# A change to a kernel

A Trainium2 kernel in raw Bass. Each change is traced through the code before it is run; then its result is given, and at the end why.

## The inputs

From the reference program:

~~~python
D_MODEL = 1024
BATCH = 1
SEQ = 256
DEPTH = 2
N_MIXERS = 2
N_ATTN_LAYERS = (DEPTH + 1) // 2
N_HGRN_LAYERS = DEPTH // 2
ATT_HEADS = 16
ATT_HEAD_DIM = 64
ATT_KV_HEADS = 2
Q_LORA_RANK = 256
IDX_HEADS = 8
IDX_DIM = 128
INDEX_TOPK = 256
Q_BLOCK = 128
ATT_KV_DIM = ATT_KV_HEADS * ATT_HEAD_DIM
ATT_IN_DIM = Q_LORA_RANK + 2 * ATT_KV_DIM + IDX_DIM + IDX_HEADS
HGRN_EXPAND = 128
HGRN_HEADS = D_MODEL // HGRN_EXPAND
HGRN_F_DIM = HGRN_HEADS * HGRN_EXPAND
HGRN_V_DIM = D_MODEL // HGRN_HEADS
HGRN_CHUNK = 64
HGRN_IN_DIM = 2 * HGRN_F_DIM + D_MODEL + D_MODEL
D_FF = -(-8 * D_MODEL // (3 * 256)) * 256
ROPE_THETA = 500000.0
ATT_ROT_DIM = ATT_HEAD_DIM // 4
IDX_ROT_DIM = IDX_DIM // 4
DEEPNORM_ALPHA = (2 * DEPTH) ** 0.25
DEEPNORM_BETA = (8 * DEPTH) ** -0.25
LN_EPS = 1e-5
RMS_EPS = 1e-6
DEPTH_2 = 1
CHUNK = 64
GLA_HEADS = 4
GLA_DK = 128
GLA_DV = 256
GLA_LOWRANK = 16
GLA_GATE_TEMP = 16.0
MLA_HEADS = 8
MLA_Q_LORA = 384
MLA_KV_LORA = 256
MLA_NOPE = 128
def setup_inputs(seed=0):
    out = dict(first_inputs(seed))
    for name, value in second_inputs(seed + 1).items():
        if name != "x":
            out[name + "_2"] = value
    return out
def setup_inputs(seed=0):
    import zlib
    import numpy as np
    out = dict(_drawn_inputs(seed))
    spreads = {}
    factors = {'att_g_cq': 7.5,
     'att_g_ik': 7.673,
     'att_b_ik': 8.0,
     'hgrn_g_norm': 7.647,
     'gla_norm_2': 27.536,
     'q_norm_2': 8.0,
     'kv_norm_2': 8.0,
     'b_gate_2': 8.0,
     'post_mix_norm_2': 3.307,
     'pre_ffn_norm_2': 3.423,
     'post_ffn_norm_2': 17.106,
     'b_a2_2': 3.976}
    for name, (base, spread) in spreads.items():
        noise = np.random.default_rng([zlib.crc32(name.encode()), seed]).standard_normal(out[name].shape)
        drawn = base * np.exp(spread * noise) if base else spread * noise
        out[name] = __import__('jax').numpy.asarray(drawn.astype(out[name].dtype))
    for name, factor in factors.items():
        out[name] = (out[name] * factor).astype(out[name].dtype)
    return out
~~~

## The kernel

This version passes the check below. Parts that the changes do not touch are left out, as marked.

~~~python
import math
import numpy as np
import concourse.bass as bass
from concourse import mybir
from contextlib import ExitStack
F32 = mybir.dt.float32
F32R = mybir.dt.float32r
BF16 = mybir.dt.bfloat16
I32 = mybir.dt.int32
ALU = mybir.AluOpType
ACT = mybir.ActivationFunctionType
AX = mybir.AxisListType
T = 256
D = 1024
P = 128
# ... lines 16 to 27 left out
CH = 64
NCH = T // CH
LEVELS = [128, 64, 32, 16, 8, 4, 2, 1]
MASKED = [0] + LEVELS[2:]
# ... lines 32 to 41 left out
        self.sem, self.n, self.read = sem, 0, {}
    def up(self, k=1):
        self.n += k
        return k
    def now(self):
        return self.n
    def due(self, engine, k=1):
        self.read[id(engine)] = self.read.get(id(engine), 0) + k
        return self.read[id(engine)]
# ... lines 51 to 132 left out
def build(nc, A, out, marks):
    ctx = ExitStack()
    with ctx:
# ... lines 136 to 153 left out
        lmask = sb("lmask", [P, len(MASKED), CH], BF16)
# ... lines 155 to 202 left out
        row_i, col_i, xor_i = (cut(13312 + j * CH, CH).bitcast(I32) for j in range(3))
        row_f, col_f, apart, far, ge = (*(cut(13504 + j * CH, CH) for j in range(4)), cut(13760, 6, CH))
# ... lines 205 to 208 left out
        masked_a = cut(15360, 2, len(MASKED) * CH)
        at_h = cut(16256, 2, 3, P)
# ... lines 211 to 228 left out
        ps = ctx.enter_context(nc.psum_tensor("ps", [P, 8, 512], F32))
# ... lines 230 to 235 left out
        def signals(names):
            return [Signal(sem(n)) for n in names.split()]
        consts, reduced, xt_ps, xt_done, xh_done, x_ready, nh_done, nx_ready = signals(
            "consts reduced xt_ps xt_done xh_done x_ready nh_done nx_ready")
        gains_in = sem("gains_in")
        y0_ps, var_ready, rs_ready, xn_ready, x2_ready, h2_ready = signals(
            "y0_ps var_ready rs_ready xn_ready x2_ready h2_ready")
        gu_ps, tp_ps, hh_done, v0_ps = signals("gu_ps tp_ps hh_done v0_ps")
        numbers, trig_done, reduced_t, trig_t_done = signals("numbers trig_done reduced_t trig_t_done")
        (first_lo,) = signals("first_lo")
        cqh_done, sq_done, ss_ps, rs_cq, iq_ps, iq_done, q_ps, q1_rot, q1_done, kr_done, kis_ready, k_rot = signals(
            "cqh_done sq_done ss_ps rs_cq iq_ps iq_done q_ps q1_rot q1_done kr_done kis_ready k_rot")
        kd_ps, kpad_done, score_ps, scored = signals("kd_ps kpad_done score_ps scored")
        ki_var, ki_rstd, cq_ready, kd_ready, kt_ps, kt_ready = signals(
            "ki_var ki_rstd cq_ready kd_ready kt_ps kt_ready")
        iq_rot, iqt_ps, iqt_done, ix_ps, relu_done, q_copied, taken, best = signals(
            "iq_rot iqt_ps iqt_done ix_ps relu_done q_copied taken best")
        q_rot, qt_ps, qt_done, sel_done = signals("q_rot qt_ps qt_done sel_done")
        lg_ps, lg_free, nmx_ready, p_ready, pn_ready, pt_ps, pts_done, ot_ps, oh_done = signals(
            "lg_ps lg_free nmx_ready p_ready pn_ready pt_ps pts_done ot_ps oh_done")
# ... lines 256 to 263 stand in the diff
        lat_scaled, kx_done, lat_ps, m_a, m_d = signals("lat_scaled kx_done lat_ps m_a m_d")
        FIRST = dict(marks)
        t_wo, t_ffn0, t_hi, t_hx, t_hwo, t_ffn1 = (FIRST[k] for k in ("wo", "ffn0", "hi", "hx", "hwo", "ffn1"))
        t_rest, t_gv, t_gq, t_gk, t_gg, t_gate, t_gwo, t_uq, t_ukv, t_mwo, t_out, t_ffn2 = (FIRST[k] for k in (
            "rest", "gv", "gq", "gk", "gg", "gate", "gwo", "uq", "ukv", "mwo", "out", "ffn2"))
# ... lines 269 to 281 left out
        def hi(act, n):
            act.wait_ge(stage_in[ring(n)], come[n])
            part = slice(0, TW if n else KD * IW)
            nc.scalar.activation(wh[:, ring(n), part], stage[:, ring(n), part], ACT.Copy).then_inc(hi_done, 1)
# ... lines 286 to 290 left out
        def hi_until(act, n):
            while his[0] <= min(n, len(tiles) - 1):
                hi(act, his[0])
                his[0] += 1
        V = nc.vector
# ... lines 296 to 334 left out
        def rows_t(pe, n, t, bank, k_hi, k_lo, start, stop, src=None, halves=(0, 1)):
            low_ready(pe, n)
            s, x = ring(n), slice(t * P, (t + 1) * P)
            high, low = src or (xh, xl)
            for c in halves:
                for k in range(2):
                    o = k * D + c * 512
                    last = mm3(ps[:, bank + c, :], (high[:, k_hi + k, x], low[:, k_lo + k, x]),
                               (wh[:, s, o:o + 512], wl[:, s, o:o + 512]), start and k == 0, stop and k == 1, skip=True)
            return last
        def setup_pool(pool):
# ... lines 346 to 352 left out
            nc.gpsimd.memset(restart[:, 0:T:CH], 0.0)
            nc.gpsimd.memset(mbias[:], 0.0).then_inc(pool_step.sem, pool_step.up())
            pool.wait_ge(pool_step.sem, pool_step.now())
            nc.gpsimd.memset(mbias[0:CH, CH:P], -BIG)
            nc.gpsimd.memset(mbias[0:CH, 2 * P + CH:3 * P], -BIG)
# ... lines 358 to 364 left out
        def setup_pool2(pool):
            nc.gpsimd.iota(row_i, [[0, CH]], base=0, channel_multiplier=1)
            nc.gpsimd.iota(col_i, [[1, CH]], base=0, channel_multiplier=0).then_inc(numbers.sem, numbers.up())
# ... lines 368 to 384 left out
        def step(dve, ins):
            ins.then_inc(dve_step.sem, dve_step.up())
            dve.wait_ge(dve_step.sem, dve_step.now())
        def reduce_angles(dve, x, n, y, width):
            for c in range(2):
                cols = slice(c * width, (c + 1) * width)
                last = V.tensor_scalar(n[:, cols], x[:, cols], 1 / (2 * math.pi), 0.0 if c else 0.25, ALU.mult, ALU.add)
            step(dve, last)
            step(dve, V.tensor_scalar(n, n, MAGIC, MAGIC, ALU.add, ALU.subtract))
            for part in TURN:
                step(dve, V.scalar_tensor_tensor(out=y if part is TURN[-1] else x, in0=n, scalar=-part, in1=x,
                                                 op0=ALU.mult, op1=ALU.add))
            step(dve, V.tensor_scalar(y[:, 0:width], y[:, 0:width], math.pi / 2, None, ALU.add))
# ... lines 398 to 403 left out
        def setup_dve(dve):
# ... lines 405 to 410 left out
            step(dve, V.tensor_copy(f24, pos_i))
            for t in range(2):
                last = V.tensor_scalar(ang24[:, 0, t * 24:(t + 1) * 24], inv24, f24[:, t:t + 1], None, ALU.mult)
            step(dve, last)
            step(dve, V.tensor_copy(ang24[:, 1, :], ang24[:, 0, :]))
# ... lines 416 to 418 left out
        def setup_dve2(dve):
            l0, l1, top = gt[:, 16:24], gt[:, 24:32], lb_x[:, 16:24]
            step(dve, V.tensor_tensor(top, l0, l1, ALU.max))
# ... lines 422 to 424 left out
            step(dve, V.tensor_copy(trig_t[:, 1, :], pos_t))
            step(dve, V.tensor_scalar(trig_t[:, 0, :], trig_t[:, 1, :], inv_t, None, ALU.mult))
            step(dve, V.tensor_copy(trig_t[:, 1, :], trig_t[:, 0, :]))
# ... lines 428 to 436 left out
            for x in (apart, row_f):
                V.tensor_scalar(far, x, float(CH), float(-CH), ALU.is_ge, ALU.mult).then_inc(dve_step.sem, dve_step.up())
                dve.wait_ge(dve_step.sem, dve_step.now())
                V.tensor_tensor(x, x, far, ALU.add).then_inc(dve_step.sem, dve_step.up())
# ... lines 441 to 455 left out
            V.tensor_tensor(top, lb_x[:, 0:8], lb_x[:, 8:16], ALU.add).then_inc(dve_step.sem, dve_step.up())
# ... lines 457 to 463 left out
            V.tensor_tensor(lb, lb_x[:, 0:8], lb_x[:, 8:16], ALU.add).then_inc(dve_step.sem, dve_step.up())
# ... lines 465 to 467 left out
            V.tensor_scalar(one_lb, lb, -1.0, 1.0, ALU.mult, ALU.add).then_inc(dve_step.sem, dve_step.up())
# ... lines 469 to 474 left out
        def setup_x_act(act):
# ... lines 476 to 478 left out
            for c in range(4):
                nc.scalar.activation(two(xh, c), two(x_raw, c), ACT.Copy).then_inc(xh_done.sem, xh_done.up())
        def x_lo(dve, c, src):
            dve.wait_ge(xh_done.sem, xh_done.due(dve))
            V.tensor_tensor(two(xl, c), two(src, c), two(xh, c).bitcast(F32), ALU.subtract
            ).then_inc(x_ready.sem, x_ready.up())
        def rope(engine, step, done, scratch, x, cs, heads, half):
# ... lines 486 to 491 left out
            engine.tensor_tensor(m[3], lo_, sin, ALU.mult).then_inc(step.sem, step.up())
            engine.wait_ge(step.sem, step.now())
            engine.tensor_tensor(lo_, m[0], m[1], ALU.subtract)
            engine.tensor_tensor(up, m[2], m[3], ALU.add).then_inc(done.sem, done.up())
            engine.wait_ge(done.sem, done.now())
        def rope_ps(dve, done, x, cos, sin, half, to, m_ps, m_sb, scale=None):
# ... lines 498 to 505 left out
            step(dve, times(m_sb[1], lo_, sin))
            V.tensor_tensor(to[..., 0:half], m_ps[0], m_sb[0], ALU.subtract)
            V.tensor_tensor(to[..., half:2 * half], m_ps[1], m_sb[1], ALU.add).then_inc(done.sem, done.up())
# ... lines 509 to 517 left out
        def dsa_pe(pe):
            pe.wait_ge(consts.sem, consts.due(pe, 2))
            keep_warm(7, 14)
            for t in range(2):
                x = slice(t * P, (t + 1) * P)
                for k in range(KD):
                    if t == 0 and k == 0:
                        pe.wait_ge(first_lo.sem, 1)
                    if t == 0 and k % 2 == 0:
                        pe.wait_ge(x_ready.sem, x_ready.due(pe))
# ... lines 528 to 620 left out
            pe.wait_ge(x_ready.sem, x_ready.due(pe, 2))
            for j in range(4):
                last = rows_t(pe, t_wo + j, 0, 4, 2 * j, 2 * j, j == 0, j == 3)
            last.then_inc(y0_ps.sem, y0_ps.up())
            for j in range(4):
                rows_t(pe, t_wo + j, 1, 6, 2 * j, 2 * j, j == 0, j == 3).then_inc(used, 1)
                if j == 2:
                    flip_pe(pe, 0, 4, x_res)
        def attend_pe(pe, pairs, logits, weighted):
            def value(i):
                pe.wait_ge(pts_done.sem, pts_done.due(pe))
                if i >= 2:
                    pe.wait_ge(x_ready.sem, x_ready.due(pe))
# ... lines 634 to 654 left out
        def attend_act(act, pairs, scale, outputs):
# ... lines 656 to 666 left out
            for i in range(pairs):
                act.wait_ge(pt_ps.sem, pt_ps.due(act))
                nc.scalar.activation(pts[:, i % 2, :, :], ps[:, 4:6, 0:3 * P], ACT.Copy
# ... lines 670 to 677 left out
        def attend_dve(dve, pairs, scale, bias, outputs):
            def masked(i):
# ... lines 680 to 683 left out
                V.tensor_tensor(x, ps[:, 2 * (i % 2):2 * (i % 2) + 2, 0:3 * P],
                                bias.unsqueeze(1).to_broadcast([P, 2, 3 * P]), ALU.add
# ... lines 686 to 689 left out
                V.tensor_reduce(mx[:, :, 0], x[:, :, 0:P], AX.X, ALU.max)
                V.tensor_reduce(mx[:, :, 1], x[:, :, P:3 * P], AX.X, ALU.max
# ... lines 692 to 720 left out
        def dsa_act(act):
# ... lines 722 to 729 left out
            hi_until(act, 3)
            act.wait_ge(used, 2)
            act.wait_ge(c_in, 16)
            for k in range(2):
                last = nc.scalar.activation(hh[:, 20 + k, :], bank2(0)[:, k, :], ACT.Copy, scale=gt[:, 44 + k:45 + k])
# ... lines 735 to 737 left out
            hi_until(act, 4)
# ... lines 739 to 744 left out
            def index_plain(t):
                act.wait_ge(iq_rot.sem, iq_rot.due(act))
                nc.scalar.activation(iq[:, t, :].rearrange("p (h f) -> p h f", h=IH)[:, :, 2 * IROT:],
                                     heads_of(4 + 2 * t, P)[:, :, 2 * IROT:], ACT.Copy, scale=small[:, 4 + t:5 + t]
                ).then_inc(iq_done.sem, iq_done.up())
            def index_turned(t):
                act.wait_ge(iqt_ps.sem, iqt_ps.due(act))
                for b in range(2):
                    nc.scalar.activation(iqt[:, 4 * b:4 * b + 4, t * P:(t + 1) * P], bank4(4 + 2 * t + b), ACT.Copy
# ... lines 754 to 757 left out
            hi_until(act, 5)
            index_turned(1)
            hi_until(act, 6)
# ... lines 761 to 767 left out
            hi_until(act, 7)
            act.wait_ge(used, 4)
            nc.scalar.activation(kr, bank2(2), ACT.Copy).then_inc(kr_done.sem, kr_done.up())
            act.wait_ge(q_ps.sem, q_ps.due(act))
            for c in range(2):
                last = nc.scalar.activation(q[:, 0, c * 512:(c + 1) * 512], ps[:, 1 + 2 * c, :], ACT.Copy,
# ... lines 774 to 776 left out
            for t in range(2):
                for gr in range(KVH):
                    nc.scalar.activation(kd[:, t, gr, :, :],
                                         kr[:, t, gr * HD:(gr + 1) * HD].unsqueeze(1).to_broadcast([P, 2, HD]), ACT.Copy
                    ).then_inc(kd_ready.sem, kd_ready.up())
            hi_until(act, 8)
            act.wait_ge(q1_rot.sem, q1_rot.due(act))
            nc.scalar.activation(q[:, 1, :].rearrange("p (h f) -> p h f", h=HEADS)[:, :, 2 * ROT:],
                                 heads_of(6, HD)[:, :, 2 * ROT:], ACT.Copy, scale=small[:, 5:6]
            ).then_inc(q1_done.sem, q1_done.up())
            act.wait_ge(kd_ps.sem, kd_ps.due(act))
            for e in range(2):
                last = nc.scalar.activation(kpad[e * HD:(e + 1) * HD, :, e, :], bank2(2)[e * HD:(e + 1) * HD, :, :], ACT.Copy)
            last.then_inc(kpad_done.sem, kpad_done.up())
            for c in range(4):
                act.wait_ge(qt_ps.sem, qt_ps.due(act))
                nc.scalar.activation(two(qt, c), bank2(4 + c), ACT.Copy).then_inc(qt_done.sem, qt_done.up())
            hi_until(act, 10)
            def outputs(i):
                nc.scalar.activation(xh[:, i, :], ps[:, 6 + i % 2, 0:T], ACT.Copy
                ).then_inc(oh_done.sem, oh_done.up())
            attend_act(act, HEADS // 2, HD ** -0.5, outputs)
        def dsa_dve(dve):
# ... lines 800 to 803 left out
            step(dve, last)
# ... lines 805 to 812 left out
            step(dve, last)
            step(dve, V.tensor_tensor(ki, ki, kg[:, 0:1, :].to_broadcast([P, 2, P]), ALU.mult))
            step(dve, V.tensor_tensor(ki, ki, kg[:, 1:2, :].to_broadcast([P, 2, P]), ALU.add))
# ... lines 816 to 842 left out
            step(dve, last)
            dve.wait_ge(kt_ps.sem, kt_ps.due(dve))
            V.tensor_copy(kit, ps[:, 3, P:3 * P]).then_inc(kt_ready.sem, kt_ready.up())
            halves = ((0, P), (P, 3 * P))
            done = [None, None]
            def best_eight(ts):
                found = {}
                for t in ts:
                    if done[t]:
                        dve.wait_ge(taken.sem, done[t])
                    V.max(top8[:, t, :], score[:, halves[t][0]:halves[t][1]]).then_inc(best.sem, best.up())
                    found[t] = best.now()
                for t in ts:
                    x = score[:, halves[t][0]:halves[t][1]]
# ... lines 857 to 881 left out
            step(dve, V.tensor_scalar(mask, score, TAKEN, -BIG, ALU.not_equal, ALU.mult))
# ... lines 883 to 887 left out
            def outputs(i):
                V.tensor_tensor(xl[:, i, :], ps[:, 6 + i % 2, 0:T], xh[:, i, :].bitcast(F32), ALU.subtract
                ).then_inc(x_ready.sem, x_ready.up())
            attend_dve(dve, HEADS // 2, HD ** -0.5, sbias[:], outputs)
        def dsa_pool(pool):
# ... lines 893 to 904 left out
            gp.tensor_tensor(up, m[2], m[3], ALU.add).then_inc(k_rot.sem, k_rot.up())
# ... lines 906 to 923 left out
        def flip_act(act, t, bank):
            for b in range(2):
                act.wait_ge(xt_ps.sem, xt_ps.due(act))
                nc.scalar.activation(xh[:, 4 * b:4 * b + 4, t * P:(t + 1) * P], bank4(bank + b), ACT.Copy
                ).then_inc(xh_done.sem, xh_done.up())
        def flip_dve(dve, t, bank):
            for b in range(2):
# ... lines 931 to 933 left out
                ).then_inc(x_ready.sem, x_ready.up())
# ... lines 935 to 953 left out
        def layer_norm_dve(dve, t, bank, g, b_, gains, done):
            y = ps[:, bank:bank + 2, :]
            V.scalar_tensor_tensor(out=y, in0=wide(x_res[:, t, :]), scalar=ALPHA, in1=y, op0=ALU.mult, op1=ALU.add
# ... lines 957 to 966 left out
            for b in range(2):
                c = slice(b * 512, (b + 1) * 512)
                V.scalar_tensor_tensor(out=x_res[:, t, c], in0=ps[:, bank + b, :], scalar=root_of(t),
                                       in1=gain[b_][:, c], op0=ALU.mult, op1=ALU.add).then_inc(done.sem, done.up())
        def rms_add_dve(dve, t, bank, g, gains, done):
# ... lines 972 to 974 left out
            V.scalar_tensor_tensor(out=var_of(t), in0=mean_of(t), scalar=mean_of(t), in1=var_of(t),
                                   op0=ALU.mult, op1=ALU.add).then_inc(var_ready.sem, var_ready.up())
# ... lines 977 to 981 left out
            for b in range(2):
                x = x_res[:, t, b * 512:(b + 1) * 512]
                V.scalar_tensor_tensor(out=x, in0=ps[:, bank + b, :], scalar=root_of(t), in1=x,
                                       op0=ALU.mult, op1=ALU.add).then_inc(done.sem, done.up())
        def pre_act(act, t, bank):
# ... lines 987 to 996 left out
            for b in range(2):
                nc.scalar.activation(ps[:, bank + b, :], x_res[:, t, b * 512:(b + 1) * 512], ACT.Copy,
# ... lines 999 to 1013 left out
        def ffn_pe(pe, base, G, TP, flip, src=None, after=None):
# ... lines 1015 to 1024 left out
            def turn(p):
                pe.wait_ge(h_mul.sem, mul + 2 * p + 2)
                if p >= 2:
                    pe.wait_ge(h_ready.sem, ready + p - 1)
                for f in range(2):
                    for t in range(2):
                        o = (2 * f + t) * P
                        last = nc.tensor.transpose(ps[:, TP + p % 2, o:o + P], hp[:, p % 2, t, f * P:(f + 1) * P], ident[:])
                last.then_inc(tp_ps.sem, tp_ps.up())
            for i in range(4):
                if i < 2:
                    pe.wait_ge(x_ready.sem, x_ready.due(pe))
# ... lines 1037 to 1046 left out
            for i in range(4):
                if i < 2:
                    pe.wait_ge(x_ready.sem, x_ready.due(pe))
                product(base + i, 1).then_inc(used, 1)
                if i == 2:
                    turn(0)
            for p in range(2, PAIRS):
# ... lines 1054 to 1060 left out
                turn(p - 1)
            def down(j, t, halves=(0, 1)):
                pe.wait_ge(h_ready.sem, ready + j + 1)
                return rows_t(pe, base + NF + j, t, G + 2 - 2 * t, 2 * j, 2 * j, j == 0, j == PAIRS - 1, (hh, hl), halves)
            for j in range(PAIRS - 4):
# ... lines 1066 to 1071 left out
                if j == 0:
                    turn(PAIRS - 1)
# ... lines 1074 to 1087 left out
        def ffn_act(act, base, TP, G):
            nc.scalar.preload_act_table(ACT.Silu)
            mul = h_mul.seen(act)
            def round_up(p):
                act.wait_ge(tp_ps.sem, tp_ps.due(act))
                nc.scalar.activation(hh[:, 2 * p:2 * p + 2, :], bank2(TP + p % 2), ACT.Copy
                ).then_inc(hh_done.sem, hh_done.up())
            for p in range(PAIRS):
                n = base + 2 * p
                for t in range(2):
# ... lines 1098 to 1105 left out
                    hi_until(act, n + 5 + t)
# ... lines 1107 to 1111 left out
        def ffn_dve(dve, base, TP, G):
# ... lines 1113 to 1122 left out
                    V.tensor_tensor(hp[:, p % 2, t, :], silu_g[:, p % 2, t, :], ps[:, pair_bank(G, p, t), 256:512], ALU.mult
                    ).then_inc(h_mul.sem, h_mul.up())
                if p >= 1:
                    low(p - 1)
            low(PAIRS - 1)
# ... lines 1128 to 1136 stand in the diff
                    pe.wait_ge(x_ready.sem, x_ready.due(pe))
                last = rows_t(pe, t_hi + j, 0, 4, 2 * j, 2 * j, j == 0, j == 3)
                if j == 2:
                    flip_pe(pe, 1, 0, x_res)
            last.then_inc(v0_ps.sem, v0_ps.up())
            for j in range(4):
                if j < 2:
                    pe.wait_ge(x_ready.sem, x_ready.due(pe))
                rows_t(pe, t_hi + j, 1, 6, 2 * j, 2 * j, j == 0, j == 3).then_inc(used, 1)
            def f_tile(j):
                if j:
                    pe.wait_ge(grown.sem, 7 * (j - 1) + 1)
# ... lines 1149 to 1158 left out
            def scores(h):
                if h == 6:
                    pe.wait_ge(grown.sem, 22)
                    pe.wait_ge(x_done.sem, 7)
                j, e = h // 2, h % 2
                qs = [lev[:, l * LEV + e * T:l * LEV + (e + 1) * T] for l in range(8)]
                ks = [lev[:, l * LEV + (2 + e) * T:l * LEV + (3 + e) * T] for l in range(8)]
                def chunks(column, k_, q_):
                    for c in range(NCH):
# ... lines 1168 to 1174 stand in the diff
                for l in range(1, 6):
                    pe.wait_ge(grown.sem, 7 * j + l)
                    pe.wait_ge(carried.sem, 7 * j + l)
                    chunks(6 - l, ks[l], qs[l])
                pe.wait_ge(grown.sem, 7 * j + 6)
                pe.wait_ge(carried.sem, 7 * j + 6)
                pe.wait_ge(cross_ready.sem, h)
                for i in range(2):
                    c = 2 * i * CH
                    mm(ps[0:CH, 7, P + i * CH:P + (i + 1) * CH], ks[6][:, c:c + CH], qs[6][:, c + CH:c + 2 * CH], start=True, stop=True)
                pe.wait_ge(grown.sem, 7 * j + 7)
                pe.wait_ge(carried.sem, 7 * j + 7)
                mm(ps[:, 7, 0:P], ks[7][:, 0:P], qs[7][:, P:T], start=True, stop=True).then_inc(levels_ps.sem, levels_ps.up())
            def values(h):
                pe.wait_ge(at_ready.sem, h + 1)
                pe.wait_ge(cross_ready.sem, h + 1)
                j, e = h // 2, h % 2
                if e == 0:
                    pe.wait_ge(normed.sem, j)
                else:
                    pe.wait_ge(squared.sem, h)
                o_ = [ps[:, 6, e * T + t * P:e * T + (t + 1) * P] for t in range(2)]
                val = [hv[:, t, h * P:(h + 1) * P] for t in range(2)]
                mm(o_[0], at_h[:, e, 0, :], val[0], start=True, stop=True)
                mm(o_[1], at_h[:, e, 2, :], val[0], start=True, stop=False)
                mm(o_[1], at_h[:, e, 1, :], val[1], start=False, stop=True).then_inc(av_ps.sem, av_ps.up())
            def turn(j):
                pe.wait_ge(normed.sem, j + 1)
                for e in range(2):
                    for t in range(2):
# ... lines 1205 to 1212 stand in the diff
            pe.wait_ge(hg_v.sem, 4)
            for j in range(2):
                f_tile(j + 1)
                scores(2 * j)
                if j:
                    values(2 * j - 1)
                x_tile(2 * j + 3)
                scores(2 * j + 1)
                values(2 * j)
                x_tile(2 * j + 4)
            f_tile(3)
            scores(4)
# ... lines 1225 to 1249 stand in the diff
                out_rows(j, 1).then_inc(used, 1)
                if j == 2:
                    flip_pe(pe, 0, 4, x_res)
        def grow(l, d):
# ... lines 1254 to 1259 left out
            at = 2 * T - (2 * T >> (l - 1)) if l else 0
            return ps[:, 3 if l else 0, at:at + (2 * T >> l)]
        def hgrn_act(act):
            act.wait_ge(reduced_t.sem, reduced_t.due(act))
# ... lines 1264 to 1270 stand in the diff
                nc.scalar.activation(to, to, ACT.Ln, bias=1.0).then_inc(act_step.sem, act_step.up())
                act.wait_ge(act_step.sem, act_step.now())
                nc.scalar.activation(to, to, ACT.Exp, scale=-1.0).then_inc(done.sem, done.up())
            def f_gate(j):
# ... lines 1275 to 1283 left out
            def carries(j):
                for l in range(1, 8):
                    d = 1 << (l - 1)
                    if l == 1:
                        act.wait_ge(based.sem, j + 1)
                    else:
                        act.wait_ge(grown.sem, 7 * j + l - 1)
                        act.wait_ge(carried.sem, carried.now())
                    nc.scalar.activation(carry(l, d), carry(l - 1, d), ACT.Copy).then_inc(carried.sem, carried.up())
            def crossing(h):
                act.wait_ge(levels_ps.sem, h + 1)
# ... lines 1295 to 1300 stand in the diff
                    at = h % 4 * 2 + t
                    ins = nc.scalar.activation(o_sq[:, h % 2 * 2 + t, :], ps[:, 6, h % 2 * T + t * P:h % 2 * T + (t + 1) * P],
                                               ACT.Square, accum_out=small[:, at:at + 1])
                ins.then_inc(squared.sem, squared.up())
            def roots(j):
# ... lines 1306 to 1312 left out
            def uppers(j):
                act.wait_ge(xt_ps.sem, xt_ps.due(act))
                nc.scalar.activation(two(xh, j), bank2(TURNED[j]), ACT.Copy, scale=gt[:, 43:44]
                ).then_inc(xh_done.sem, xh_done.up())
# ... lines 1317 to 1321 left out
            for j in range(2):
                f_gate(j + 1)
                crossing(2 * j)
                if j:
                    squares(2 * j - 1)
# ... lines 1327 to 1329 left out
                squares(2 * j)
                carries(j + 1)
                x_gate(2 * j + 4)
            f_gate(3)
            crossing(4)
            squares(3)
            roots(1)
# ... lines 1337 to 1353 stand in the diff
        def hgrn_dve(dve):
            V.memset(at_h, 0.0).then_inc(dve_step.sem, dve_step.up())
            for t in range(2):
                if t == 0:
                    dve.wait_ge(v0_ps.sem, v0_ps.due(dve))
                else:
                    dve.wait_ge(used, t_hi + 4)
                for c in range(2):
                    V.tensor_copy(hv[:, t, c * 512:(c + 1) * 512], ps[:, 4 + 2 * t + c, :]).then_inc(hg_v.sem, hg_v.up())
# ... lines 1363 to 1369 stand in the diff
                kind, j = HX_X[n]
                dve.wait_ge(x_sig.sem, n + 1)
                to = hq[:, j % 3, :] if kind == "q" else hgate[:, j, :, :].rearrange("p t c -> p (t c)")
                V.tensor_tensor(to, ps[:, 1 + n % 2, :], sig[:, n % 2, :], ALU.mult).then_inc(x_done.sem, x_done.up())
            def growth(j):
                dve.wait_ge(levels_ps.sem, 2 * j)
                dve.wait_ge(x_done.sem, HX_X.index(("q", j)) + 1)
                V.tensor_scalar(lev[:, 2 * T:4 * T], ps[:, 0, :], -1.0, 1.0, ALU.mult, ALU.add)
                V.tensor_tensor(lev[:, 0:2 * T], hq[:, j % 3, :], ps[:, 0, :], ALU.mult).then_inc(based.sem, based.up())
                dve.wait_ge(based.sem, based.now())
                for l in range(1, 8):
                    d = 1 << (l - 1)
                    if l > 1:
                        dve.wait_ge(grown.sem, grown.now())
                        dve.wait_ge(carried.sem, 7 * j + l - 1)
                    n = 2 * T // (2 * d)
                    by = total(l - 1).rearrange("p (n a) -> p a n", a=2).unsqueeze(3).to_broadcast([P, 2, n, d])
                    V.tensor_tensor(grow(l, d), grow(l - 1, d), by, ALU.mult).then_inc(grown.sem, grown.up())
            def mask(h):
                dve.wait_ge(levels_ps.sem, h + 1)
                b = level_bank(h)
                V.tensor_tensor(masked_a, ps[:, b:b + 2, 0:len(MASKED) * CH],
                                lmask[:, :, :].rearrange("p l t -> p (l t)").unsqueeze(1).to_broadcast(
# ... lines 1393 to 1402 stand in the diff
                for e in range(2):
                    for t in range(2):
                        x = hgate[:, j, t, e * P:(e + 1) * P]
                        at = 16 + j % 2 * 4 + 2 * e + t
                        ins = V.scalar_tensor_tensor(out=x, in0=ps[:, 6, e * T + t * P:e * T + (t + 1) * P],
                                                     scalar=small[:, at:at + 1], in1=x, op0=ALU.mult, op1=ALU.mult)
                ins.then_inc(normed.sem, normed.up())
            def lowers(j):
                dve.wait_ge(xh_done.sem, xh_done.due(dve))
                V.scalar_tensor_tensor(out=two(xl, j), in0=bank2(TURNED[j]), scalar=gt[:, 43:44], in1=two(xh, j).bitcast(F32),
                                       op0=ALU.mult, op1=ALU.subtract).then_inc(x_ready.sem, x_ready.up())
            totals(0)
            x_product(0)
            growth(0)
            x_product(1)
            x_product(2)
            for j in range(2):
                if j:
                    place(2 * j - 1)
                mask(2 * j)
                place(2 * j)
                totals(j + 1)
                if j:
                    norm(j - 1)
                x_product(2 * j + 3)
                growth(j + 1)
                mask(2 * j + 1)
                x_product(2 * j + 4)
# ... lines 1431 to 1451 stand in the diff
                hi_until(act, first + 5 + 2 * t)
                root_act(act, t, which)
                if t:
                    hi_until(act, first + 8)
                if double:
                    pre_act(act, t, banks[t])
                if t == 0:
                    hi_until(act, first + 6)
# ... lines 1460 to 1471 left out
        def gla_pe(pe, flip):
            def head(o, t, done=False):
                return tile_b(pe, t_rest + o, [(t, 0, ps[:, o, t * T:(t + 1) * T])], done=done,
                              fresh=None if o else (x_ready, 4))
# ... lines 1476 to 1510 left out
            def scores(h):
                b = ps[:, 4 + h % 2, :]
                k_ = kdec[:, h, :]
                mm(b[0:CH, 0:T], k_[:, 0:CH], gqh[:, 0, h, :], start=True, stop=True)
                mm(b[CH:P, CH:T], k_[:, CH:P], gqh[:, 1, h, CH:T], start=True, stop=True)
                mm(b[0:CH, T:T + P], k_[:, P:P + CH], gqh[:, 2, h, P:T], start=True, stop=True)
                mm(b[CH:P, T + CH:T + P], k_[:, P + CH:T], gq[:, h, P + CH:T], start=True, stop=True).then_inc(ga_ps.sem, ga_ps.up())
            def values(h):
                pe.wait_ge(ga_at.sem, ga_at.due(pe))
                for j in range(2):
                    o_ = ps[:, 6 + h % 2, j * T:(j + 1) * T]
                    c = h * GV + j * P
                    mm(o_[:, 0:P], gv[:, 0, c:c + P], at_g[:, h % 2, 0:P], start=True, stop=True)
                    mm(o_[:, P:T], gv[:, 0, c:c + P], at_g[:, h % 2, P:T], start=True, stop=False)
                    last = mm(o_[:, P:T], gv[:, 1, c:c + P], at_g[:, h % 2, T:T + P], start=False, stop=True)
                last.then_inc(go_ps.sem, go_ps.up())
# ... lines 1527 to 1534 left out
            for h in range(GH):
                scores(h)
# ... lines 1537 to 1540 left out
                values(h)
# ... lines 1542 to 1559 left out
        def gla_act(act):
            for o in range(GATES_AT):
                n = t_rest + o
                hi_until(act, n + 4)
# ... lines 1564 to 1575 left out
                if j < 2:
                    nc.scalar.activation(gq[:, 2 * j:2 * j + 2, :], b, ACT.Copy, scale=GK ** -0.5
                    ).then_inc(b2_a.sem, b2_a.up())
                elif j < 4:
                    nc.scalar.activation(gk[:, 2 * j - 4:2 * j - 2, :], b, ACT.Copy).then_inc(b2_a.sem, b2_a.up())
# ... lines 1581 to 1593 left out
            def gate(j):
                hi_until(act, t_gate + j + 4)
# ... lines 1596 to 1607 left out
            def squares(h):
                act.wait_ge(go_ps.sem, go_ps.due(act))
                nc.scalar.activation(g_sq[:, h % 2, :], ps[:, 6 + h % 2, :], ACT.Square
                ).then_inc(go_sq.sem, go_sq.up())
# ... lines 1612 to 1618 left out
            def uppers(h):
                act.wait_ge(xt_done.sem, xt_done.due(act))
                nc.scalar.activation(two(xh, h), two(sg, h), ACT.Copy).then_inc(nh_done.sem, nh_done.up())
            for h in range(GH):
# ... lines 1623 to 1626 left out
                squares(h)
                if h < 2:
                    sigmoid(h)
            for h in range(GH - 1):
                uppers(h)
            roots(GH - 1)
            uppers(GH - 1)
            hi_until(act, t_gwo + 4)
            sigmoid(2)
            sigmoid(3)
        def gla_dve(dve):
# ... lines 1638 to 1658 left out
            for h in range(GH):
                V.tensor_tensor_scan(gb[:, h, :], restart[:], z[:, h * T:(h + 1) * T], 0.0, ALU.mult, ALU.add
                ).then_inc(dve_step.sem, dve_step.up())
                dve.wait_ge(dve_step.sem, dve_step.now())
            ends = gb[:, :, CH - 1:T:CH]
            V.tensor_copy(fl[:, :, 0:3], ends[:, :, 1:4]).then_inc(dve_step.sem, dve_step.up())
            V.tensor_tensor(fl[:, :, 3:5], ends[:, :, 1:3], ends[:, :, 2:4], ALU.add
            ).then_inc(dve_step.sem, dve_step.up())
            dve.wait_ge(dve_step.sem, dve_step.now())
            V.tensor_tensor(fl[:, :, 5:6], fl[:, :, 3:4], ends[:, :, 3:4], ALU.add
            ).then_inc(dve_step.sem, dve_step.up())
            by_chunk = flat(gb).rearrange("p (c t) -> p c t", t=CH)
            V.tensor_tensor(flat(kdec).rearrange("p (c t) -> p c t", t=CH),
                            by_chunk[:, :, CH - 1:CH].to_broadcast([P, GH * NCH, CH]), by_chunk, ALU.subtract
# ... lines 1673 to 1676 left out
            for c0 in range(3):
                V.tensor_copy(gqh[:, c0, :, c0 * CH:(c0 + 1) * CH], gq[:, :, c0 * CH:(c0 + 1) * CH]
                ).then_inc(dve_step.sem, dve_step.up())
                for c in range(c0 + 1, NCH):
                    f = {(0, 1): 0, (1, 2): 1, (2, 3): 2, (0, 2): 3, (1, 3): 4, (0, 3): 5}[c0, c]
                    V.tensor_tensor(gqh[:, c0, :, c * CH:(c + 1) * CH], gq[:, :, c * CH:(c + 1) * CH],
                                    fl[:, :, f:f + 1].to_broadcast([P, GH, CH]), ALU.mult
                    ).then_inc(dve_step.sem, dve_step.up())
            V.memset(at_g, 0.0).then_inc(gqh_done.sem, gqh_done.up())
            def weights(h):
                dve.wait_ge(ga_ps.sem, ga_ps.due(dve))
                b, x = ps[:, 4 + h % 2, :], at_g[:, h % 2, :]
                V.tensor_copy(x[0:CH, :], b[0:CH, 0:3 * P]).then_inc(dve_step.sem, dve_step.up())
                V.tensor_copy(x[CH:P, CH:T], b[CH:P, CH:T]).then_inc(dve_step.sem, dve_step.up())
                V.tensor_copy(x[CH:P, T + CH:T + P], b[CH:P, T + CH:T + P]).then_inc(ga_at.sem, ga_at.up())
            weights(0)
            for h in range(GH):
# ... lines 1694 to 1700 left out
                for j in range(2):
                    ins = V.scalar_tensor_tensor(out=sg[:, 2 * h + j, :], in0=y[:, j, :], scalar=gt[:, 36 + j:37 + j],
# ... lines 1703 to 1724 left out
        def mla_pe(pe):
            pe.wait_ge(x_ready.sem, x_ready.due(pe))
# ... lines 1727 to 1768 left out
            pe.wait_ge(x_ready.sem, x_ready.due(pe, 2))
            for j in range(4):
                tile_a(pe, t_mwo + j, 4 + j)
            for j in range(4):
                pe.wait_ge(x_ready.sem, x_ready.due(pe))
                last = rows_t(pe, t_out + j, 0, 0, 2 * j, 14 + 2 * j, j == 0, j == 3, (hh, hl))
            last.then_inc(y0_ps.sem, y0_ps.up())
            for j in range(3):
                rows_t(pe, t_out + j, 1, 2, 2 * j, 14 + 2 * j, j == 0, False, (hh, hl)).then_inc(used, 1)
            j = 3
            rows_t(pe, t_out + j, 1, 2, 2 * j, 14 + 2 * j, False, True, (hh, hl), (0,))
            flip_pe(pe, 0, 0, hs)
            rows_t(pe, t_out + j, 1, 2, 2 * j, 14 + 2 * j, False, True, (hh, hl), (1,)).then_inc(used, 1)
        def mla_act(act):
            for i, (c0, c1) in enumerate(((GLR, GLR + QL2), (GLR + QL2, GLR + QL2 + KVL2))):
# ... lines 1784 to 1794 left out
                for t in range(2):
                    ins = nc.scalar.activation(tk[:, t, c0:c1], tk[:, t, c0:c1], ACT.Copy,
# ... lines 1797 to 1800 left out
            hi_until(act, t_gwo + 7)
            act.wait_ge(used, t_gwo + 4)
            act.wait_ge(xt_done.sem, xt_done.due(act))
            nc.scalar.activation(xh[:, 0:5, :], lat, ACT.Copy).then_inc(xh_done.sem, xh_done.up())
            for j, (to, n, b) in enumerate(((qn[:, 0:4, :], t_uq + 1, 6), (qn[:, 4:8, :], t_uq + 2, 0),
                                            (kn[:, 0:4, :], t_ukv, 2), (kn[:, 4:8, :], t_ukv + 1, 6))):
                hi_until(act, n + 3)
                act.wait_ge(used, n + 1)
                nc.scalar.activation(to, ps[:, b:b + 2, :].rearrange("p b (k t) -> p (b k) t", t=T), ACT.Copy
                ).then_inc(m_a.sem, m_a.up())
            hi_until(act, t_mwo + 3)
            def outputs(i):
                nc.scalar.activation(two(xh, i), bank2(6 + i % 2), ACT.Copy).then_inc(oh_done.sem, oh_done.up())
# ... lines 1814 to 1816 left out
            hi_until(act, t_out + 1)
            for c in range(4):
                act.wait_ge(xt_done.sem, xt_done.due(act))
                nc.scalar.activation(two(hh, c), bank2(4 + c), ACT.Copy).then_inc(xh_done.sem, xh_done.up())
                if c:
                    hi_until(act, t_out + min(1 + c, 3))
        def mla_dve(dve):
            dve.wait_ge(xh_done.sem, xh_done.due(dve))
            V.tensor_tensor(xl[:, 0:5, :], lat, xh[:, 0:5, :].bitcast(F32), ALU.subtract
            ).then_inc(x_ready.sem, x_ready.up())
# ... lines 1827 to 1835 left out
            V.tensor_tensor(tmp2[:, 2, :], tmp2[:, 2, :], tmp2[:, 3, :], ALU.add
# ... lines 1837 to 1847 left out
            for x, (y, w, op) in enumerate(((q1, q2, ALU.subtract), (q2, q1, ALU.add))):
# ... lines 1849 to 1863 left out
            def outputs(i):
                V.tensor_tensor(two(xl, i), bank2(6 + i % 2), two(xh, i).bitcast(F32), ALU.subtract
                ).then_inc(x_ready.sem, x_ready.up())
            attend_dve(dve, MH // 2, (MN + MR) ** -0.5, mbias[:], outputs)
            dve.wait_ge(gates_done.sem, 4)
            for c in range(5):
                if c < 4:
# ... lines 1871 to 1874 left out
                    V.tensor_tensor(bank2(4 + c), bank2(4 + c), two(ya, c), ALU.add
                    ).then_inc(xt_done.sem, xt_done.up())
                if c:
                    dve.wait_ge(xh_done.sem, xh_done.due(dve))
                    V.tensor_tensor(hl[:, 12 + 2 * c:14 + 2 * c, :], bank2(3 + c), two(hh, c - 1).bitcast(F32),
                                    ALU.subtract).then_inc(x_ready.sem, x_ready.up())
# ... lines 1881 to 1910 left out
        def _(act):
            setup_x_act(act)
            hi_until(act, 2)
# ... lines 1914 to 1926 left out
            boundary_act(act, t_hwo, (4, 2), 0)
# ... lines 1928 to 1938 left out
            hi_until(act, len(tiles))
# ... lines 1940 to 2009 left out
~~~

## The check

Each version is built for the chip and then run in the instruction-level simulator with its race detector on. The run must end, and the outputs must be finite and agree with the reference within bounds. A version can fail by a data race, a semaphore race, a deadlock, NaN or inf, wrong values, a read of memory that it has not written, or a refusal by the build. The simulator fills memory that was never written with NaN and refuses most reads of bytes that still belong to an earlier tile.

## Change 1, to the kernel above

~~~diff
--- before.py
+++ after.py
@@ -256,8 +256,8 @@
         s_done, h_mul, h_ready = signals("s_done h_mul h_ready")
         lb_in, lb_exp, hg_v, f_sig, x_sig, x_done, squared, hg_rs, normed = signals(
             "lb_in lb_exp hg_v f_sig x_sig x_done squared hg_rs normed")
-        based, grown, carried, levels_ps, cross_ready, masked_ready, at_ready, av_ps = signals(
-            "based grown carried levels_ps cross_ready masked_ready at_ready av_ps")
+        based, grown, carried, levels_ps, cross_ready, masked_ready, at_summed, at_ready, av_ps = signals(
+            "based grown carried levels_ps cross_ready masked_ready at_summed at_ready av_ps")
         b2_d, b2_a, ha_ps, ha_done, z_ps, z_done, nz_done, sp_done, gb_done, kdec_e, gqh_done, gates_done = signals(
             "b2_d b2_a ha_ps ha_done z_ps z_done nz_done sp_done gb_done kdec_e gqh_done gates_done")
         ga_ps, ga_at, go_ps, go_sq, go_mean, go_rs, ya_done = signals("ga_ps ga_at go_ps go_sq go_mean go_rs ya_done")
@@ -1128,9 +1128,11 @@
             tp_ps.skip(dve, PAIRS)
         def flat(x):
             return x.rearrange("p a b -> p (a b)")
-        TURNED = (2, 0, 1, 2)
+        TURNED = (2, 2, 0, 1)
         def level_bank(h):
-            return 0 if h == 6 else 4
+            return 0 if h >= 6 else 4
+        def at_c():
+            return ps[:, 3, 0:2 * CH].rearrange("p (i t) -> p i t", i=2)
         def hgrn_pe(pe):
             for j in range(4):
                 if j < 2:
@@ -1168,7 +1170,7 @@
                         t = slice(c * CH, (c + 1) * CH)
                         mm(ps[c % 2 * CH:(c % 2 + 1) * CH, level_bank(h) + c // 2, column * CH:(column + 1) * CH],
                            k_[:, t], q_[:, t], start=True, stop=True)
-                pe.wait_ge(masked_ready.sem, h - 1 if h == 6 else h if h < 6 else 6)
+                pe.wait_ge(masked_ready.sem, h - 1 if h == 6 else h)
                 pe.wait_ge(based.sem, j + 1)
                 chunks(0, ks[0], hq[:, j % 3, e * T:(e + 1) * T])
                 chunks(6, ks[0], qs[0])
@@ -1205,8 +1207,8 @@
                         last = nc.tensor.transpose(ps[:, TURNED[j], e * T + t * P:e * T + (t + 1) * P],
                                                    hgate[:, j, t, e * P:(e + 1) * P], ident[:])
                 last.then_inc(xt_ps.sem, xt_ps.up())
-            def out_rows(j, t):
-                return rows_t(pe, t_hwo + j, t, 2 if t else 4, 2 * j, 2 * j, j == 0, j == 3)
+            def out_rows(j, t, halves=(0, 1)):
+                return rows_t(pe, t_hwo + j, t, 2 if t else 4, 2 * j, 2 * j, j == 0, j == 3, halves=halves)
             f_tile(0)
             for n in range(3):
                 x_tile(n)
@@ -1225,25 +1227,26 @@
             values(3)
             scores(5)
             x_tile(7)
+            scores(6)
             values(4)
-            scores(6)
             pe.wait_ge(x_done.sem, 8)
             turn(0)
             values(5)
             scores(7)
-            pe.wait_ge(masked_ready.sem, 7)
+            pe.wait_ge(masked_ready.sem, 6)
+            pe.wait_ge(x_ready.sem, x_ready.due(pe))
+            out_rows(0, 0, (0,))
+            values(6)
             turn(1)
-            pe.wait_ge(masked_ready.sem, 8)
-            pe.wait_ge(x_ready.sem, x_ready.due(pe))
-            out_rows(0, 0)
-            pe.wait_ge(x_ready.sem, x_ready.due(pe))
-            out_rows(1, 0)
-            values(6)
-            turn(2)
+            out_rows(0, 0, (1,))
             values(7)
             pe.wait_ge(x_ready.sem, x_ready.due(pe))
+            out_rows(1, 0, (0,))
+            turn(2)
+            out_rows(1, 0, (1,))
+            turn(3)
+            pe.wait_ge(x_ready.sem, x_ready.due(pe))
             out_rows(2, 0)
-            turn(3)
             pe.wait_ge(x_ready.sem, x_ready.due(pe))
             out_rows(3, 0).then_inc(y0_ps.sem, y0_ps.up())
             for j in range(4):
@@ -1264,7 +1267,8 @@
             nc.scalar.activation(trig_t[:, :, :], trig_t[:, :, :], ACT.Sin).then_inc(trig_t_done.sem, trig_t_done.up())
             nc.scalar.preload_act_table_set("natural_log_exp_and_others")
             def sigmoid(n, source, to, done):
-                hi_until(act, n + 4)
+                if n < t_hwo - 1:
+                    hi_until(act, n + 4)
                 act.wait_ge(used, n + 1)
                 nc.scalar.activation(to, source, ACT.Exp, scale=-1.0).then_inc(act_step.sem, act_step.up())
                 act.wait_ge(act_step.sem, act_step.now())
@@ -1295,6 +1299,11 @@
                 nc.scalar.activation(at_h[:, h % 2, 2, :], ps[:, 7, 0:P], ACT.Copy)
                 nc.scalar.activation(at_h[0:CH, h % 2, 0:2, CH:P], ps[0:CH, 7, P:2 * P].rearrange("p (i t) -> p i t", i=2),
                                      ACT.Copy).then_inc(cross_ready.sem, cross_ready.up())
+            def placed(h):
+                act.wait_ge(at_summed.sem, h - 3)
+                nc.scalar.activation(at_h[0:CH, h % 2, 0:2, 0:CH], at_c()[0:CH, :, :], ACT.Copy)
+                nc.scalar.activation(at_h[CH:P, h % 2, 0:2, CH:P], at_c()[CH:P, :, :], ACT.Copy
+                ).then_inc(at_ready.sem, at_ready.up())
             def squares(h):
                 act.wait_ge(av_ps.sem, h + 1)
                 for t in range(2):
@@ -1337,17 +1346,22 @@
             crossing(5)
             carries(3)
             x_gate(7)
+            placed(4)
             squares(4)
             crossing(6)
             uppers(0)
+            placed(5)
             squares(5)
             roots(2)
+            placed(6)
             crossing(7)
+            hi_until(act, t_hwo + 3)
+            squares(6)
             uppers(1)
-            squares(6)
-            uppers(2)
+            placed(7)
             squares(7)
             roots(3)
+            uppers(2)
             uppers(3)
             load_gain(act, 0, A["ln_g"][1, 0, :])
             load_gain(act, 1, A["ln_b"][1, 0, :])
@@ -1363,7 +1377,7 @@
             def totals(j):
                 dve.wait_ge(f_sig.sem, j + 1)
                 if j > 0:
-                    dve.wait_ge(at_ready.sem, at_ready.now())
+                    dve.wait_ge(at_ready.sem, min(2 * j - 1, 4))
                 for l in range(6):
                     step(dve, V.tensor_reduce(total(l + 1), total(l).rearrange("p (n a) -> p n a", a=2), AX.X, ALU.mult))
             def x_product(n):
@@ -1393,10 +1407,15 @@
                                     [P, 2, len(MASKED) * CH]), ALU.mult).then_inc(masked_ready.sem, masked_ready.up())
             def place(h):
                 dve.wait_ge(masked_ready.sem, h + 1)
-                at_c = ps[:, 3, 0:2 * CH].rearrange("p (i t) -> p i t", i=2)
-                step(dve, V.tensor_reduce(at_c, masked_a.rearrange("p i (l t) -> p i t l", t=CH), AX.X, ALU.add))
-                V.tensor_copy(at_h[0:CH, h % 2, 0:2, 0:CH], at_c[0:CH, :, :])
-                V.tensor_copy(at_h[CH:P, h % 2, 0:2, CH:P], at_c[CH:P, :, :]).then_inc(at_ready.sem, at_ready.up())
+                step(dve, V.tensor_reduce(at_c(), masked_a.rearrange("p i (l t) -> p i t l", t=CH), AX.X, ALU.add))
+                V.tensor_copy(at_h[0:CH, h % 2, 0:2, 0:CH], at_c()[0:CH, :, :])
+                V.tensor_copy(at_h[CH:P, h % 2, 0:2, CH:P], at_c()[CH:P, :, :]).then_inc(at_ready.sem, at_ready.up())
+            def summed(h):
+                dve.wait_ge(masked_ready.sem, h + 1)
+                dve.wait_ge(at_ready.sem, h)
+                V.tensor_reduce(at_c(), masked_a.rearrange("p i (l t) -> p i t l", t=CH), AX.X, ALU.add
+                ).then_inc(at_summed.sem, at_summed.up())
+                dve.wait_ge(at_summed.sem, at_summed.now())
             def norm(j):
                 dve.wait_ge(hg_rs.sem, j + 1)
                 dve.wait_ge(x_done.sem, HX_X.index(("g", j)) + 1)
@@ -1431,21 +1450,21 @@
             place(3)
             mask(4)
             totals(3)
+            growth(3)
             norm(1)
-            growth(3)
-            place(4)
+            summed(4)
+            x_product(7)
             mask(5)
-            x_product(7)
-            place(5)
+            summed(5)
             mask(6)
-            place(6)
             lowers(0)
+            summed(6)
+            norm(2)
             mask(7)
+            summed(7)
             lowers(1)
-            norm(2)
-            place(7)
+            norm(3)
             lowers(2)
-            norm(3)
             lowers(3)
         def boundary_act(act, first, banks, which, double=False):
             for t in range(2):
~~~

### Trace

1. Hunks, in order.
 - New semaphore `at_summed`.
 - `TURNED` becomes (2, 2, 0, 1); `level_bank(h)` is 0 for h of 6 and 7; `at_c()` names `ps[:, 3, 0:128]` as two 64-column blocks.
 - `scores` waits `masked_ready` at h for h = 7 (was 6).
 - `out_rows` takes `halves`.
 - The PE tail is reordered: `scores(6)` before `values(4)`, `turn` calls between half rows, the `masked_ready` 7 and 8 waits replaced by 6.
 - `sigmoid` skips `hi_until` for the last tile.
 - ACT gains `placed(h)` for h = 4..7, writing `at_h` from bank 3; the ACT tail is reordered and gains `hi_until(act, t_hwo + 3)`.
 - `totals` waits `at_ready` at `min(2 * j - 1, 4)`.
 - DVE gains `summed(h)`; the DVE tail is reordered.

2. `at_ready` now has two incrementing engines. DVE `place(0..3)` gives 1..4 and ACT `placed(4..7)` gives 5..8. Can an ACT increment arrive among the first four? `placed(4)` waits `at_summed` at 4-3 = 1, and `summed(4)` first runs `dve.wait_ge(at_ready.sem, h)` with h = 4. So 4 is reached before the fifth increment can start. `placed(7)` waits 4, the count after `summed(7)`. No wait can be met by another producer.

3. `totals`: j=1 waits 1, after `place(0)`; j=2 waits 3, after `place(2)`; j=3 waits 4, after `place(3)`. These equal the DVE-issued counts at those points, so no later ACT increment is demanded. Bank 3 totals are then written only after the copies out of `at_c` finished.

4. Bank 3 columns 0..127 under the new split. `summed(4)` writes them after `growth(3)`. `growth` at l=2 reads `total(1)`, also in bank 3, but l=3 and later each wait `grown.now()`, so that read is over. Then ACT reads in `placed(4)`; `summed(5)` waits `at_ready` 5, `summed(6)` waits 6, `summed(7)` waits 7. Could PE write bank 3 at the same time? Only `out_rows(j, 1)` uses bank 3, and PE passed `values(7)`, which waits `at_ready` 8. The Trainium skill's PSUM page says two engines on one bank and quadrant collide; here writer and reader alternate by semaphore.

5. `placed` writes `at_h[:, h % 2]`. Is the old reader `values(h-2)` finished? `placed(4)` follows `squares(3)` on ACT, which waited `av_ps` 4, covering `values(2)`. `placed(5)` also follows that `squares(3)`, covering `values(3)`. `placed(6)` follows `squares(4)`, and `placed(7)` follows `squares(5)`. `crossing(6)` and `crossing(7)` stand after `squares(4)` and `squares(5)` likewise. The regions (0:64 by 0:64, 64:128 by 64:128) are the ones the DVE copies filled, disjoint from those of `crossing`. Shapes are 64 by 2 by 64 on both sides; ACT may read PSUM and write SBUF. The increment sits on the second of two ACT copies, and the Trainium skill gives that queue as strict FIFO.

6. `masked_a` has one copy. `summed` ends by waiting its own `at_summed.now()`, so `mask(5)`, `mask(6)` and `mask(7)` cannot overwrite it during a reduction.

7. Banks 0 and 1. `scores(6)` waits `grown` 22 and `x_done` 7: `growth(3)` has read bank 0 through `total(0)`, and `x_product(6)` has read bank 1. `scores(7)` waits `masked_ready` 7, so `mask(6)` is done with both. `turn(2)` writes bank 0 and `turn(3)` bank 1 without the old wait at 8. Does anything order them after `mask(7)`? `values(7)` earlier waited `at_ready` 8, hence `placed(7)`, hence `summed(7)`, which waited `masked_ready` 8. The chain is closed.

8. Bank 2. `turn(0)` waits `x_done` 8, so `x_product(7)` has read it. `turn(1)` reuses bank 2 after PE took the x_ready increment of `lowers(0)`, the last reader; `uppers(0)` precedes that through `xh_done`. `out_rows(0, 1)` writes bank 2 only after all four `x_ready` takes.

9. Banks 4 and 5. `out_rows(0, 0, (0,))` starts in bank 4 after `masked_ready` 6, so `mask(5)` has read the last level scores there. Halves are different banks, each with its own start at j=0, k=0, so splitting one row product does not clear the other half. The x_ready wait precedes the first half and covers the second. `out_rows(1, 0, (0,))` follows the take of `lowers(1)`.

10. Bank 6: `values(4)` waits `normed` 2, `values(6)` waits `normed` 3; odd heads wait `squared` at h. `norm(1)` moved behind `growth(3)`; `growth(3)` needs only `levels_ps` 6, given by `scores(5)`, which does not need `norm(1)`. Statistics slots 20..23 are rewritten by `roots(3)` after `values(4)` had waited for `norm(1)`.

11. Cycle search.
 - PE `scores(6)` needs `growth(3)` and `carries(3)`, both before `summed(4)` and `placed(4)`.
 - `x_product(7)` needs `x_gate(7)`, just after `carries(3)`; its PE tile is before `scores(6)`.
 - `values(4)` needs `placed(4)` and `norm(1)`; `squares(4)`, `crossing(6)` and `uppers(0)` follow, with `turn(0)` issued after `values(4)`.
 - DVE `mask(6)`, `lowers(0)`, `summed(6)`: the last needs `placed(5)`, after `uppers(0)` on ACT, which waits only `at_summed` 2.
 - `values(5)`, `squares(5)`, `roots(2)`, then `norm(2)`; `placed(6)` needs `summed(6)`, issued before `norm(2)`.
 - `scores(7)` feeds `crossing(7)` and `mask(7)`; `values(6)` needs `placed(6)` and `norm(2)`.
 - `squares(6)` follows `values(6)`; `uppers(1)` follows `turn(1)`; `placed(7)` needs `summed(7)`, which stands before `lowers(1)`.
 - `values(7)`, `squares(7)`, `roots(3)`, then `norm(3)`, then `turn(3)`; `uppers(2)` stands after `roots(3)` and `turn(2)` does not wait for it.
 The order has no loop.

12. The postponed cast. The preceding `sigmoid` with n = t_hwo-2 already cast up to t_hwo+2; only t_hwo+3 moves, and `out_rows(3, 0)` is its first reader on PE, after `values(7)`. The new call stands after `crossing(7)` and before `squares(6)`, which `values(7)` needs through `squared` 7. Being later, with `used` already at t_hwo, it cannot overwrite a weight slot earlier than before. The code making `wl` is left out, but it follows `hi_done`.

13. `xh` and `xl` reuse: `uppers(0)` comes after `x_gate(7)` waited for the last input tile, and `lowers(0)` after `x_product(7)`. Both orders hold.

14. The riskiest new access is ACT reading bank 3 in `placed` against DVE refilling it, closed by `dve.wait_ge(at_ready.sem, h)`. Next is `turn(2)` in bank 0, closed through `values(7)`. No fault follows from the printed lines; the forecast is a pass, with residue in the omitted helper lines.

Verdict before the run: it passes the check (chance of passing: 86 in 100).

### Result

The version passed the check.

## Why change 1 passed

A near version deadlocked:

~~~text
DeadlockException: Deadlock detected!
simulate(): machine quiescent with 24 timeline(s) still parked — deadlock:
  core 0 I-167: parked on SemWait { wait: SyncWait { sync_type: semaphore, id: 114, ant_name: Some("used"), wait_mode: sem_ge_imm, wait_value: Some(54), wait_reg: None }, receive_overhead_ns: 0 }
  core 0 I-1857: parked on SemWait { wait: SyncWait { sync_type: semaphore, id: 112, ant_name: Some("hi_done"), wait_mode: sem_ge_imm, wait_value: Some(57), wait_reg: None }, receive_overhead_ns: 35 }
[cut]
~~~

From that version to this one:

~~~diff
--- before.py
+++ after.py
@@ -1378,5 +1378,5 @@
                 dve.wait_ge(f_sig.sem, j + 1)
                 if j > 0:
-                    dve.wait_ge(at_ready.sem, at_ready.now())
+                    dve.wait_ge(at_ready.sem, min(2 * j - 1, 4))
                 for l in range(6):
                     step(dve, V.tensor_reduce(total(l + 1), total(l).rearrange("p (n a) -> p n a", a=2), AX.X, ALU.mult))
~~~

The easiest place to break is the wait in `totals`, because change 1 gives `at_ready` a second engine: DVE `place(0..3)` contributes 1 to 4 and ACT `placed(4..7)` contributes 5 to 8.

The code's rule is that `Signal.now()` returns `self.n`, the count of all `up()` calls made so far while the program is written, by whichever engine. It is not a DVE count. The line `dve.wait_ge(at_ready.sem, min(2 * j - 1, 4))` asks for 1, 3 and 4, exactly what DVE has issued by then.

The near version differs only in `at_ready.now()`. Had DVE been written first, it would also have given 1, 3 and 4. The deadlock therefore points to ACT being written first, with its four `up()` calls already counted, so the waits become 5, 7 and 8; the order of the engine blocks is left out. `totals(1)` then waits for 5 after only `place(0)`. The fifth increment needs `placed(4)`, which needs `summed(4)`, later on DVE itself.

The parked waits on `used` 54 and `hi_done` 57 are likely the weight ring stalling behind this; the message does not name `at_ready` in what is printed. Before the change only DVE raised `at_ready`, so `now()` was safe.

The trace in hindsight. Step 3 decided it: 1, 3 and 4 recount as the DVE increments after `place(0)`, `place(2)` and `place(3)`. It did not say why the old `now()` would fail, and step 14 ranked the ACT read of bank 3 as the riskiest place instead.

Step 10 is wrong in saying that `growth(3)` needs only `levels_ps` 6: the code also makes it wait `x_done` for its q tile and `carried` 22 to 27. Its conclusion stands, since none of these depends on `norm(1)`. 

Steps 7, 10, 12 and 13 lean partly on left-out lines (input tile banks, `roots`, `hi_until` users). The simulated pass settles the ordering doubts of steps 4 to 13 for the checker. Step 5 leans on strict FIFO for an increment on the second of two ACT copies; whether that covers completion of the first on a chip is not run.

To carry over. When a change lets a second engine increment a semaphore, recheck every wait whose value is a build-time running count such as `now()`. That count can include the other engine's increments, which may depend on the waiter.
